# A change to a kernel

A Trainium2 kernel in Tile. Each change is traced through the code before it is run; then its result is given, and at the end why.

## The inputs

From the reference program:

~~~python
D_MODEL = 1024
BATCH = 1
SEQ = 1024
DEPTH = 1
DEC_BATCH = 8
DEC_SEQ = 1
PAST_LEN = 1024
PAGE_SIZE = 128
RW_HEADS = 8
RW_HEAD_DIM = 64
RW_WIDTH = RW_HEADS * RW_HEAD_DIM
DECAY_LORA = 64
AAA_LORA = 64
GATE_LORA = 128
RW_COLS = 3 * RW_WIDTH + DECAY_LORA + AAA_LORA + GATE_LORA
RW_SPLITS = (RW_WIDTH, 2 * RW_WIDTH, 3 * RW_WIDTH, 3 * RW_WIDTH + DECAY_LORA,
             3 * RW_WIDTH + DECAY_LORA + AAA_LORA)
GN_EPS = 64e-5
SWA_HEADS = 8
SWA_KV_HEADS = 2
SWA_GROUPS = SWA_HEADS // SWA_KV_HEADS
SWA_HEAD_DIM = 64
SWA_Q = SWA_HEADS * SWA_HEAD_DIM
SWA_KV = SWA_KV_HEADS * SWA_HEAD_DIM
WINDOW = 128
BLOCK = 128
ROPE_THETA = 500000.0
ROPE_DIM = SWA_HEAD_DIM // 4
MEM_LEN = 256
MEM_HEADS = 4
MEM_HEAD_DIM = 128
MEM_WIDTH = MEM_HEADS * MEM_HEAD_DIM
N_BRANCH = 3
D_FF = 4 * D_MODEL
NORM_EPS = 1e-5
IN_COLS = RW_COLS + SWA_Q + 2 * SWA_KV + MEM_WIDTH + N_BRANCH * D_MODEL
kernel_name = 'hybrid_rwkv7_swa_sink_memxattn_decode_step'
F32 = jnp.float32
~~~

## The kernel

This version passes the check below. Parts that the changes do not touch are left out, as marked.

~~~python
from contextlib import ExitStack
import numpy as np
import concourse.bass as bass
import concourse.tile as tile
from concourse import mybir
from concourse._compat import with_exitstack
F32 = mybir.dt.float32
F32R = mybir.dt.float32r
I32 = mybir.dt.int32
AF = mybir.ActivationFunctionType
ALU = mybir.AluOpType
AX = mybir.AxisListType
PSUM = bass.MemoryType.PSUM
DRAM = bass.MemoryType.DRAM
P = 128
T = 1024
NS = 8
NT = T + NS
D = 1024
KT = D // P
GR = [(0, 384), (384, 384), (768, 264)]
TT = [(i * P, P) for i in range(8)] + [(T, NS)]
RWC = 1792
NRT = RWC // P
Q0, K0, V0, X0, G0 = 1792, 2304, 2432, 2560, 3072
CH = 64
NC_ = T // CH
NEG = -1.0e30
HALF_E = 0.3032653298563167
MAGIC = float(0x5F3759DF)
HQ = NT // 4
CHAIN = {1: 0, 6: 0, 7: 0, 4: 0, 5: 1, 3: 1, 2: 2}
C_MU, C_W0, C_A0, C_KK, C_KA, C_RK, C_LW, C_LB, C_FN, C_QN, C_KN, C_XN, C_N = (
    0, 14, 18, 22, 26, 30, 34, 38, 42, 50, 51, 52, 53)
def consts():
# ... lines 36 to 38 left out
    le = (s[:, None] <= s[None, :]).astype(np.float32)
    half = np.concatenate([lt, le], axis=1)
    gmask = np.concatenate([half, half], axis=0)
    i = np.arange(P)[:, None]
    j = np.arange(2 * P)[None, :]
# ... lines 44 to 54 left out
    ang = (pos[None, :] * inv_freq[:, None]).astype(np.float64)
    cs, sn = np.cos(ang).astype(np.float32), np.sin(ang).astype(np.float32)
    rc = np.ones((P, NT), np.float32)
    rs = np.zeros((P, NT), np.float32)
    for h in (0, 64):
        rc[h:h + 8] = cs
        rc[h + 8:h + 16] = cs
        rs[h:h + 8] = -sn
        rs[h + 8:h + 16] = sn
# ... lines 64 to 69 left out
def segments(c0, n):
    out = []
    for g, (s, w) in enumerate(GR):
        a, b = max(c0, s), min(c0 + n, s + w)
        if a < b:
            out.append((g, a - s, a - c0, b - a))
    return out
@with_exitstack
def tile_step(ctx, tc, I, O):
    nc = tc.nc
    V, A, G, PE, SY = nc.vector, nc.scalar, nc.gpsimd, nc.tensor, nc.sync
    cnt = [0]
    def mk(pool, tag, shape, dt=F32, bufs=1):
        cnt[0] += 1
        return pool.tile(list(shape), dt, name=f"{tag}_{cnt[0]}", tag=tag, bufs=bufs)
    cp = ctx.enter_context(tc.tile_pool(name="cp", bufs=1, reuse_waits="tile"))
    ring = ctx.enter_context(tc.tile_pool(name="ring", bufs=1, reuse_waits="tile"))
    hp_, pm_ = ExitStack(), ExitStack()
    hp = hp_.enter_context(tc.tile_pool(name="h", bufs=1, side="right", reuse_waits="tile"))
    pm = pm_.enter_context(tc.tile_pool(name="pm", bufs=1, space=PSUM))
    dr = ctx.enter_context(tc.tile_pool(name="dr", bufs=1, space=DRAM))
    def mm_bank(shape=(P, 512)):
        return mk(pm, "mm", shape, bufs=3)
    def sm_bank(shape=(P, 512)):
        return mk(pm, "sm", shape, bufs=3)
    def cp_bank(shape=(P, 512)):
        return mk(pm, "cp", shape, bufs=2)
    def copy(eng, out, in_):
        if eng is A:
            A.activation(out, in_, AF.Copy)
        else:
            eng.tensor_copy(out, in_)
    def rsqrt(v, y, t):
        V.tensor_scalar(y.bitcast(I32), v.bitcast(I32), 1, None, op0=ALU.logical_shift_right)
        V.tensor_scalar(y.bitcast(I32), y.bitcast(I32), -1.0, MAGIC, op0=ALU.mult, op1=ALU.add)
        for _ in range(3):
            V.tensor_tensor(t, y, y, ALU.mult)
            V.scalar_tensor_tensor(t, t, -0.5, v, ALU.mult, ALU.mult)
            V.scalar_tensor_tensor(y, t, 1.5, y, ALU.add, ALU.mult)
    def const(name, shape):
        t = mk(cp, name, shape)
        SY.dma_start(t, I[name])
        return t
    ident = const("c_ident", [P, P])
    ones = mk(cp, "ones", [P, 1])
    V.memset(ones, 1.0)
    A.activation(mk(cp, "warm", [P, 1]), ones, AF.Square)
    def columns(rows):
        n = sum(r[1] for r in rows)
        vrow = mk(cp, f"vrow{n}", [n, P])
        at = 0
        for src, m, half in rows:
            if half:
                A.dma_start(vrow[at:at + m, 0:64], src)
                A.dma_start(vrow[at:at + m, 64:128], src)
            else:
                A.dma_start(vrow[at:at + m], src)
            at += m
# ... lines 128 to 133 left out
    def wload(src, a, n):
        st = mk(ring, "wst", [P, a, n], F32, 2)
        SY.dma_start(st, src)
        return st
    def wpiece(src, a, n, pool=None, tag="w", hbufs=2, eng=V, st=None):
        st = wload(src, a, n) if st is None else st
        hi = mk(pool or ring, tag + "h", [P, a, n], F32R, hbufs)
        lo = mk(pool or ring, tag + "l", [P, a, n], F32R, hbufs)
        with ExitStack() as held:
            for op in (hold.pop(0) if hold else ()):
                held.enter_context(tc.issue_after(op.ins))
            A.activation(hi, st, AF.Copy)
            last_lo[:] = [eng.tensor_tensor(lo, st, hi.bitcast(F32), ALU.subtract)]
        return hi, lo
    def dense(out, ws, xs, first=True, last=True):
        n = len(ws)
        for k in range(n):
            (wh, wl), (xh, xl) = ws[k], xs[k]
            PE.matmul(out, lhsT=wh, rhs=xh, start=first and k == 0, stop=False)
            PE.matmul(out, lhsT=wh, rhs=xl, start=False, stop=False)
            end = PE.matmul(out, lhsT=wl, rhs=xh, start=False, stop=last and k == n - 1)
        return end
    w_in = I["w_in"][0].rearrange("(k p) n -> p k n", p=P)
    h = [(mk(hp, f"hh{g}", [P, KT, w], F32R), mk(hp, f"hl{g}", [P, KT, w], F32R)) for g, (s, w) in enumerate(GR)]
    xT_d = mk(dr, "xT", [KT, P, NT])
    start = ExitStack()
    sp = start.enter_context(tc.tile_pool(name="start", bufs=1, reuse_waits="tile"))
    def norm_tile(pool, xt, rows, gain, on_act, put, bufs=3, fast=False):
        ss = mk(pool, "nss", [P, 3], F32, 3)
        sq, hn = mk(pool, "hsq", [P, D]), mk(pool, "hn", [P, D], F32, bufs)
        A.activation(sq[:rows], xt[:rows], AF.Square, accum_out=ss[:rows, 0:1])
        V.tensor_scalar(ss[:rows, 0:1], ss[:rows, 0:1], 1.0 / D, 1e-5, op0=ALU.mult, op1=ALU.add)
        rsqrt(ss[:rows, 0:1], ss[:rows, 1:2], ss[:rows, 2:3])
        (V if fast else G).tensor_tensor(hn[:rows], xt[:rows], gain[:rows], ALU.mult)
        if on_act:
            A.activation(hn[:rows], hn[:rows], AF.Copy, scale=ss[:rows, 1:2])
        else:
            V.tensor_scalar(hn[:rows], hn[:rows], ss[:rows, 1:2], None, op0=ALU.mult)
        for q in range(2):
            b = (sm_bank, cp_bank)[q]([P, 4, P])
            for k in range(4):
                PE.transpose(b[:, k, :rows], hn[:rows, (4 * q + k) * P:(4 * q + k + 1) * P], ident[:rows, :rows])
            put(b, q)
    def put_x(c0, n):
        def put(b, q):
            for g, off, boff, w in segments(c0, n):
                o = (slice(None), slice(4 * q, 4 * q + 4), slice(off, off + w))
                last[:] = (A.activation(h[g][0][o], b[:, :, boff:boff + w], AF.Copy),
                           V.tensor_tensor(h[g][1][o], b[:, :, boff:boff + w], h[g][0][o].bitcast(F32), ALU.subtract))
        return put
    xts, raw = [], []
    for i, (c0, n) in enumerate(TT):
        xt = mk(sp, "xin", [P, D], F32, 9)
        SY.dma_start(xt[:n], I["x_prompt"][0, c0:c0 + n, :] if c0 < T else I["x_sample"].rearrange("b s d -> (b s) d"))
        xts.append(xt)
        if i == 0:
# ... lines 190 to 194 left out
    last, pre = [], {}
    for i, (c0, n) in enumerate(TT):
        norm_tile(sp, xts[i], n, gmix, i in (1, 4, 7), put_x(c0, n), fast=i in (0, 1, 2))
        if i in (2, 5):
            c = 12 + len(pre)
            pre[c * P] = wpiece(None, KT, P, eng=(V, G)[1], st=raw[len(pre)])
    rows = [(I[n][0].rearrange("(a p) -> a p", p=P), m, False) for n, m in (
        ("rw_mu", 14), ("rw_w0", 4), ("rw_a0", 4), ("rw_k_k", 4), ("rw_k_a", 4))]
    rows.append((I["rw_r_k"][0].rearrange("(a h) d -> a (h d)", h=2), 4, False))
    rows += [(I[n][0].rearrange("(a p) -> a p", p=P), m, False) for n, m in (
        ("rw_ln_w", 4), ("rw_ln_b", 4), ("norm_ffn", 8))]
    rows += [(I["q_norm"], 1, True), (I["k_norm"], 1, True), (I["xq_norm"], 1, False)]
    pv = columns(rows)
    def col(c):
        return pv[:, c:c + 1]
    hsel = const("c_hsel", [P, 2])
    evs = [None, None]
    def in_proj(c0, evac):
        if not hold and evs[0] is not None:
            hold.append((evs[0],))
        w = pre.pop(c0, None) or wpiece(w_in[:, :, c0:c0 + P], KT, P, eng=G)
        for g, (s, n) in enumerate(GR):
            b = mm_bank([P, n])
            dense(b, [(w[0][:, k], w[1][:, k]) for k in range(KT)], [(h[g][0][:, k], h[g][1][:, k]) for k in range(KT)])
            op = evac(g, s, n, b)
        evs[:] = evs[1], op
    for (c0, n), xt in zip(TT, xts):
        xr = mk(sp, "xr", [P, KT, P], F32, 9)
        for q in range(2):
            b = (sm_bank, cp_bank)[q]([P, 4, P])
            for k in range(4):
                PE.transpose(b[:, k, :n], xt[:n, (4 * q + k) * P:(4 * q + k + 1) * P], ident[:n, :n])
# ... lines 227 to 231 left out
    def gates(n):
        for _ in range(min(n, len(todo))):
            i = todo.pop(0)
            def evac(g, s, w, b):
                gt = mk(hp, "gt", [P, w], F32, 2)
                op = A.activation(gt, b, AF.Tanh, scale=0.5)
                SY.dma_start(gate_d[i, :, s:s + w], gt)
                return op
            in_proj(G0 + i * P, evac)
# ... lines 241 to 244 left out
    b_d = mk(dr, "bsum", [8, 2, 2, 5, P])
    svec_d = mk(dr, "svec", [6, NS, 512])
    ys_d = mk(dr, "ysmp", [NS, 512])
    rw, rwa = ExitStack(), ExitStack()
    ra = rwa.enter_context(tc.tile_pool(name="rwkva", bufs=1, reuse_waits="tile"))
    rk = rw.enter_context(tc.tile_pool(name="rwkvk", bufs=1, side="right", reuse_waits="tile"))
    zl = mk(rk, "zl", [P, 9, NRT])
    shT = mk(ra, "shT", [P, NS, NRT])
    shr = mk(ra, "shr", [NS * NRT, P])
    SY.dma_start(shr, I["state_rwkv_shift"][0].rearrange("b (t p) -> (b t) p", p=P))
    b = sm_bank([P, NS, NRT])
    PE.transpose(b.rearrange("p a b -> p (a b)"), shr, ident[:NS * NRT, :NS * NRT])
    V.tensor_copy(shT, b)
    gmask = mk(rk, "gmask", [P, P])
    SY.dma_start(gmask, I["c_gmask"])
    xinit = mk(ra, "xinit", [P, 8, 32])
    SY.dma_start(xinit, I["c_xinit"])
    wr = mk(ra, "CK", [P, 2, 512])
    for i, nm in enumerate(("rw_w2", "rw_a2")):
        for o in (0, 64):
            SY.dma_start(wr[o:o + 64, i], I[nm][0])
    wh, wl = mk(ra, "lwh", [P, 2, 512], F32R), mk(ra, "lwl", [P, 512], F32R)
    A.activation(wh, wr, AF.Copy)
    for i in range(2):
        hs = slice(i * 64, i * 64 + 64)
        V.tensor_tensor(wl[hs], wr[hs, i], wh[hs, i].bitcast(F32), ALU.subtract)
    g2 = mk(rk, "g2", [P, 512])
    SY.dma_start(g2, I["rw_g2"][0])
    hw0 = mk(rk, "hw0", [P, 12])
    V.tensor_scalar(hw0[:, 0:8], pv[:, C_W0:C_W0 + 8], 0.5, None, op0=ALU.mult)
    V.tensor_scalar(hw0[:, 8:12], pv[:, C_KA:C_KA + 4], -1.0, 1.0, op0=ALU.mult, op1=ALU.add)
    one64 = mk(rk, "one64", [P, CH])
    V.memset(one64, 1.0)
    bvs = mk(cp, "bvs", [P, 4, NS])
    gs = mk(cp, "gs", [P, 4, NS])
    states = [[mk(rk, f"st{j}{i}", [P, P]) for i in range(2)] for j in range(4)]
    for j in range(4):
        for i in range(2):
            G.memset(states[j][i], 0.0)
    def rw_proj(mt, out):
        z = mk(ra, "z", [P, NT + 1])
        G.memset(z[:, 0:1], 0.0)
        def evac(g, s, n, b):
            return A.activation(z[:, 1 + s:1 + s + n], b, AF.Copy)
        in_proj(mt * P, evac)
        G.tensor_copy(zl[:, :, mt], z[:, T:T + 9])
        V.tensor_tensor(out[:, 0:T], z[:, 0:T], z[:, 1:T + 1], ALU.subtract)
        V.tensor_tensor(out[:, T:NT], shT[:, :, mt], z[:, T + 1:NT + 1], ALU.subtract)
        V.scalar_tensor_tensor(out, out, col(C_MU + mt), z[:, 1:NT + 1], ALU.mult, ALU.add)
    wd = mk(ra, "AT", [P, NT])
    rw_proj(12, wd)
    A.activation(wd[0:64], wd[0:64], AF.Tanh)
    wx = [mk(ra, f"lx{i}", [P, NT], F32R) for i in range(2)]
    for i in range(2):
        hs, ls = slice(i * 64, i * 64 + 64), slice(64 - i * 64, 128 - i * 64)
        A.activation(wx[i][hs], wd[hs], AF.Copy)
        V.tensor_tensor(wx[i][ls], wd[hs], wx[i][hs].bitcast(F32), ALU.subtract)
    sg = mk(rk, "sg", [P, NT])
    rw_proj(13, sg)
    A.activation(sg, sg, AF.Tanh, scale=0.5)
    V.tensor_scalar(sg, sg, 0.5, 0.5, op0=ALU.mult, op1=ALU.add)
    def pair_proj(j):
        for mt in (4 + j, j, 8 + j):
            zs = mk(ra, "zso", [P, NT])
            rw_proj(mt, zs)
            SY.dma_start(zs_d[mt], zs)
    pair_proj(0)
    mem_ = ExitStack()
    sp = mem_.enter_context(tc.tile_pool(name="mem", bufs=1, side="right", reuse_waits="tile"))
    def put_mem(t):
        def put(b, q):
            o = (slice(None), slice(4 * q, 4 * q + 4), slice(t * P, t * P + P))
            A.activation(hm[0][o], b, AF.Copy)
            V.tensor_tensor(hm[1][o], b, hm[0][o].bitcast(F32), ALU.subtract)
        return put
# ... lines 320 to 331 left out
    for hf in range(2):
# ... lines 333 to 339 left out
        for mt in range(2):
            if hf == 0:
# ... lines 342 to 348 left out
                V.tensor_tensor(mkn, bb[mt].rearrange("p (a b) -> p a b", a=4),
                                ss[:, 1].unsqueeze(2).to_broadcast([P, 4, P]), ALU.mult)
                V.tensor_tensor(mkn, mkn, xkg.unsqueeze(1).to_broadcast([P, 4, P]), ALU.mult)
                G.dma_start(O[6][0, 0, mt * P:(mt + 1) * P], mkn)
                G.dma_start(mk_d[mt], mkn)
            else:
                mvt = mk(sp, "mvt", [P, 512], F32, 2)
                A.activation(mvt, bb[mt], AF.Copy)
# ... lines 357 to 360 left out
    rp = rw.enter_context(tc.tile_pool(name="rwkvb", bufs=1, side="right", reuse_waits="tile"))
    W, Q4, HN = T // 2, T // 4, NC_ // 2
    WS = W + 2 * NS
    def unit(jj, q):
        u = 4 * jj + q
        t0 = Q4 * q
        end = q == 3
        n = WS if end else W
        tag = f'{jj}{q}'
        pr = slice(2 * jj, 2 * jj + 2)
        js = [slice((2 * jj + e) * P, (2 * jj + e + 1) * P) for e in range(2)]
        spans = [[slice(e * Q4, e * Q4 + Q4)] + ([slice(W + e * NS, W + e * NS + NS)] if end else []) for e in range(2)]
        banks = [(0, W, [(e, slice(e * Q4, e * Q4 + Q4), slice(t0, t0 + Q4)) for e in range(2)])]
        if end:
            banks.append((W, 2 * NS, [(e, slice(e * NS, e * NS + NS), slice(T, NT)) for e in range(2)]))
        zr, zk, zv = [mk(ra, nm, [P, WS]) for nm in ("zr", "zk", "zv")]
        for t, mt in ((zk, 4), (zr, 0), (zv, 8)):
            z = zs_d[mt + 2 * jj:mt + 2 * jj + 2].rearrange("j p n -> p j n")
            SY.dma_start(t[:, 0:W].rearrange("p (j n) -> p j n", j=2), z[:, :, t0:t0 + Q4])
            if end:
                SY.dma_start(t[:, W:n].rearrange("p (j n) -> p j n", j=2), z[:, :, T:NT])
        lw, aa = mk(ra, "lw", [P, WS]), mk(ra, "aa", [P, WS])
        for s, w, cols in banks:
            for x, t in enumerate((lw, aa)):
                hs = slice(x * 64, x * 64 + 64)
                b = sm_bank([P, w])
                for e, c, ts in cols:
                    PE.matmul(b[:, c], lhsT=wh[:, x, js[e]], rhs=wx[x][:, ts], start=True, stop=False)
                    PE.matmul(b[:, c], lhsT=wl[hs, js[e]], rhs=wx[x][hs, ts], start=False, stop=True)
                for e, c, ts in cols:
                    i = 4 * x + 2 * jj + e
                    A.activation(t[:, s + c.start:s + c.stop], b[:, c], AF.Tanh, bias=hw0[:, i:i + 1], scale=0.5)
        V.tensor_scalar(lw[:, :n], lw[:, :n], -HALF_E, -HALF_E, op0=ALU.mult, op1=ALU.add)
        V.tensor_scalar(aa[:, :n], aa[:, :n], 0.5, 0.5, op0=ALU.mult, op1=ALU.add)
        if end:
            sv = mk(ra, "sv", [P, 2, 6, NS])
            A.activation(sv[:, :, 1], lw[:, W:n].rearrange("p (j n) -> p j n", j=2), AF.Exp)
        for c in range(HN):
            cs = slice(c * CH, c * CH + CH)
            V.tensor_tensor_scan(lw[:, cs], one64, lw[:, cs], 0.0, ALU.mult, ALU.add)
        kk, tmp = mk(ra, "kk", [P, WS]), mk(ra, "tmp", [P, WS])
        for e in range(2):
            for c in spans[e]:
                A.activation(tmp[:, c], zk[:, c], AF.Square, scale=col(C_KK + 2 * jj + e))
                A.activation(kk[:, c], zk[:, c], AF.Copy, scale=col(C_KK + 2 * jj + e))
        tl = [(i * P, P) for i in range(4)] + ([(W, 2 * NS)] if end else [])
        sb = sm_bank([P, 2, 2, 5])
        for i, (c0, w) in enumerate(tl):
            PE.matmul(sb[:w, 0, :, i], lhsT=tmp[:, c0:c0 + w], rhs=hsel, start=True, stop=True)
        sn = mk(ra, "sn", [P, 4, 2, 5])
        V.tensor_scalar(sn[:, 0, :, 0:4], sb[:, 0, :, 0:4], 1e-24, None, op0=ALU.max)
        G.memset(sn[:, 0, :, 4], 1.0)
        G.memset(sn[:, 3, :, 4], 0.0)
        if end:
            V.tensor_scalar(sn[0:2 * NS, 0, :, 4], sb[0:2 * NS, 0, :, 4], 1e-24, None, op0=ALU.max)
        rsqrt(sn[:, 0], sn[:, 2], sn[:, 1])
        for e in range(2):
            i = 2 * jj + e
            for c in spans[e]:
                V.tensor_scalar(tmp[:, c], aa[:, c], col(C_KA + i), hw0[:, 8 + i:9 + i], op0=ALU.mult, op1=ALU.add)
        V.tensor_tensor(zk[:, :n], zk[:, :n], tmp[:, :n], ALU.mult)
        for e in range(2):
            for c in spans[e]:
                V.scalar_tensor_tensor(tmp[:, c], zr[:, c], col(C_RK + 2 * jj + e), zk[:, c], ALU.mult, ALU.mult)
        for i, (c0, w) in enumerate(tl):
            PE.matmul(sb[:w, 1, :, i], lhsT=tmp[:, c0:c0 + w], rhs=hsel, start=True, stop=True)
        V.tensor_copy(sn[:, 3, :, 0:4], sb[:, 1, :, 0:4])
# ... lines 428 to 430 left out
        PE.transpose(b, sn[:, 2:4].rearrange("p a h i -> p (a h i)"), ident)
        snt = mk(ra, "shr", [20, P])
        A.activation(snt, b, AF.Copy)
        SY.dma_start(b_d[u].rearrange("a h i t -> (a h i) t"), snt)
        rn, bv = mk(ra, "rn", [P, WS]), mk(rp, "bv", [P, WS], F32, 2)
        for i, t in enumerate((rn, bv)):
            for hh in range(2):
                SY.dma_start(t[hh * 64:hh * 64 + 64, :n],
                             b_d[u, i, hh].rearrange("i t -> (i t)")[:n].partition_broadcast(64))
        V.tensor_tensor(kk[:, :n], kk[:, :n], rn[:, :n], ALU.mult)
        V.tensor_tensor(bv[:, :n], bv[:, :n], zv[:, :n], ALU.mult)
        V.tensor_tensor(aa[:, :n], aa[:, :n], kk[:, :n], ALU.mult)
        if end:
# ... lines 444 to 447 left out
            PE.transpose(b, sv.rearrange("p e a b -> p (e a b)"), ident)
            svt = mk(ra, "shr", [NS * NRT, P])[0:12 * NS]
            A.activation(svt, b, AF.Copy)
            for e in range(2):
                SY.dma_start(svec_d.rearrange("a b n -> (a b) n")[:, js[e]], svt[e * 6 * NS:(e + 1) * 6 * NS])
        def ch(t):
            return t[:, 0:W].rearrange("p (c t) -> p c t", t=CH)
        gc = mk(rp, "gc", [P, HN], F32, 2)
        ex = tmp[:, 0:HN * (CH + 1)].rearrange("p (c t) -> p c t", c=HN)
        G.memset(ex[:, :, 0:1], 1.0)
        A.activation(ex[:, :, 1:CH + 1], ch(lw), AF.Exp)
        A.activation(lw[:, 0:W], lw[:, 0:W], AF.Exp, scale=-1.0)
        G.tensor_copy(gc, ex[:, :, CH])
        BR, CK = mk(rp, "BR", [P, HN, 2, CH], F32, 2), mk(ra, "CK", [P, HN, 2, CH])
        V.scalar_tensor_tensor(BR[:, :, 0], ch(kk), -1.0, ex[:, :, 0:CH], ALU.mult, ALU.mult)
        V.tensor_tensor(CK[:, :, 0], ch(aa), ch(lw), ALU.mult)
        V.tensor_tensor(BR[:, :, 1], ch(zr), ex[:, :, 1:CH + 1], ALU.mult)
        V.tensor_tensor(CK[:, :, 1], ch(zk), ch(lw), ALU.mult)
        yield
        GM = mk(rp, "GM", [P, HN, 2, P], F32, 2)
        for c4 in range(2):
            bb = [sm_bank([P, 4, P]), sm_bank([P, 4, P])]
            for i in range(4):
                for hh in range(2):
                    hs = slice(hh * 64, hh * 64 + 64)
                    PE.matmul(bb[hh][:, i], lhsT=CK[hs, 4 * c4 + i].rearrange("p a t -> p (a t)"),
                              rhs=BR[hs, 4 * c4 + i].rearrange("p a t -> p (a t)"), start=True, stop=True)
            for hh in range(2):
                V.tensor_tensor(GM[:, 4 * c4:4 * c4 + 4, hh], bb[hh], gmask.unsqueeze(1).to_broadcast([P, 4, P]), ALU.mult)
        gm = GM.rearrange("p c h t -> p (c h) t")
        for k in range(2):
            ks = slice(32 * k, 32 * k + 32)
            SY.dma_start(a_d[u, :, k].rearrange("m s t -> s m t"), gm[ks, :, ks])
        for x in range(2):
            xs_ = slice(4 * x, 4 * x + 4)
            G.tensor_tensor(CK[:, xs_].rearrange("p c a t -> p c (a t)"), CK[:, xs_].rearrange("p c a t -> p c (a t)"),
                            gc[:, xs_].unsqueeze(2).to_broadcast([P, 4, P]), ALU.mult)
        CKT, UV = mk(rp, "CKT", [P, HN, P], F32, 2), mk(rp, "UV", [P, HN, P], F32, 2)
        for x in range(2):
            b = sm_bank([P, 4, P])
            for i in range(4):
                PE.transpose(b[:, i], CK[:, 4 * x + i].rearrange("p a t -> p (a t)"), ident)
            A.activation(CKT[:, 4 * x:4 * x + 4], b, AF.Copy)
        b = sm_bank([P, 4, P])
        for i in range(4):
            PE.transpose(b[:, i], zv[:, i * P:(i + 1) * P], ident)
        for par in range(2):
            A.activation(UV[64:128].rearrange("p (c e) v -> p c e v", e=2)[:, :, par], b[par * 64:par * 64 + 64], AF.Copy)
        XW = mk(rp, "XW", [64, 16, 32])
        V.transpose(XW[32:64], gm[0:32, :, 32:64])
        AT = mk(ra, "AT", [P, NT])[:, :1024].rearrange("p (s t) -> p s t", t=32)
        SY.dma_start(AT, a_d[u].rearrange("m k s t -> (m k) s t").unsqueeze(0).to_broadcast([4, 32, 32, 32]))
        X = mk(rp, "X", [P, 8, 32])
        V.tensor_copy(X, xinit)
        for s in range(31):
            r, w = s // 4 + 1, 31 - s
            xt = mk(ra, "xt", [P, 80])
            o = xt[:, :r * w].rearrange("p (a b) -> p a b", b=w)
            V.tensor_tensor(o, X[:, 0:r, s:s + 1].to_broadcast([P, r, w]), AT[:, s:s + 1, s + 1:].to_broadcast([P, r, w]),
                            ALU.mult)
            V.tensor_tensor(X[:, 0:r, s + 1:], X[:, 0:r, s + 1:], o, ALU.add)
        yield
        SY.dma_start(x_d[u].rearrange("m k (c q) t -> q (m k) c t", q=4), X)
        for k in range(2):
            ks = slice(32 * k, 32 * k + 32)
            SY.dma_start(gm[ks, :, ks], x_d[u, :, k].rearrange("m c t -> c m t"))
        V.transpose(XW[0:32], gm[0:32, :, 0:32])
        XP = mk(rp, "Y", [32, 16, 32])
        for x in range(2):
            b = cp_bank([64, 8, 64])
            for i in range(8):
                two = slice(2 * i, 2 * i + 2)
                if x == 0:
                    PE.matmul(b[:, i], lhsT=XW[32:64, two].rearrange("p m t -> p (m t)"), rhs=gm[32:64, two, 32:64],
                              start=True, stop=True)
                else:
                    PE.matmul(b[:, i], lhsT=XW[0:32, two].rearrange("p m t -> p (m t)"), rhs=XP[:, two],
                              start=True, stop=True)
            for k in range(2):
                o = gm[0:32, k::2, 32:64] if x else XP[:, k::2]
                A.activation(o, b[32 * k:32 * k + 32, :, 32 * k:32 * k + 32], AF.Copy)
        Y = mk(rp, "Y", [P, 4, P])
        UVc = UV.rearrange("p (e c) v -> p e c v", e=2)
        Yc = Y.rearrange("p (e i) v -> p e i v", e=2)
        both = [(e, hh, slice(hh * 64, hh * 64 + 64)) for e in range(2) for hh in range(2)]
        for cc in range(4):
            ST = [states[2 * jj + e] for e in range(2)]
            S, S2 = [t[cc % 2] for t in ST], [t[(cc + 1) % 2] for t in ST]
            cs = [cc, 4 + cc]
            pp = cp_bank([P, 2, P])
            for e in range(2):
                PE.matmul(pp[:, e], lhsT=BR[:, cs[e]].rearrange("p a t -> p (a t)"), rhs=S[e], start=e == 0, stop=True,
                          skip_group_check=e > 0)
            for e, hh, hs in both:
                PE.matmul(pp[0:64, e, hs], lhsT=GM[64:128, cs[e], hh, 0:64], rhs=UV[64:128, cs[e], hs], start=False,
                          stop=True, skip_group_check=True)
            pt = mk(rp, "pt", [64, 2, P], F32, 2)
            A.activation(pt, pp[0:64], AF.Copy)
            pz = cp_bank([P, 512])
            pu, ps = pz[0:64, 0:2 * P].rearrange("p (e v) -> p e v", e=2), pz[:, 2 * P:3 * P].rearrange("p (e v) -> p e v", e=2)
            for e, hh, hs in both:
                PE.matmul(pu[:, e, hs], lhsT=GM[0:64, cs[e], hh, 0:64], rhs=pt[:, e, hs], start=True, stop=True)
            A.activation(UVc[0:64, :, cc], pu, AF.Copy)
            for e, hh, hs in both:
                PE.matmul(ps[hs, e], lhsT=CKT[:, cs[e], hs], rhs=UV[:, cs[e], hs], start=True, stop=True)
            for e, hh, hs in both:
                V.scalar_tensor_tensor(S2[e][hs, hs], S[e][hs, hs], gc[hs, cs[e]:cs[e] + 1], ps[hs, e], ALU.mult, ALU.add)
            for e, hh, hs in both:
                PE.matmul(pp[64:128, e, hs], lhsT=GM[:, cs[e], hh, 64:128], rhs=UV[:, cs[e], hs], start=False, stop=True,
                          skip_group_check=True)
            A.activation(Yc[(cc % 2) * 64:(cc % 2) * 64 + 64, :, cc // 2], pp[64:128], AF.Copy)
        if end:
            b = cp_bank([P, 2, P])
            for e in range(2):
                PE.transpose(b[:, e], states[2 * jj + e][0], ident)
            so = mk(rp, "so", [P, 2, 64])
            for hh in range(2):
                hs = slice(hh * 64, hh * 64 + 64)
                A.activation(so[hs], b[hs, :, hs], AF.Copy)
            for e in range(2):
                i = 4 * jj + 2 * e
                SY.dma_start(O[2][0, 0, i:i + 2].rearrange("h v k -> (h v) k"), so[:, e])
        st = mk(rp, "gst", [P, 8, 6])
        ag = mk(rp, "gag", [P, 8, 2])
        for i in range(8):
            V.bn_stats(st[:, i], Y[:, i // 2, (i % 2) * 64:(i % 2) * 64 + 64])
            V.bn_aggr(ag[:, i], st[:, i])
        vv = mk(rp, "gvv", [P, 3, 8])
        V.tensor_scalar(vv[:, 0], ag[:, :, 1], 64e-5, None, op0=ALU.add)
        rsqrt(vv[:, 0], vv[:, 1], vv[:, 2])
        for i in range(8):
            ys = Y[:, i // 2, (i % 2) * 64:(i % 2) * 64 + 64]
            V.tensor_scalar(ys, ys, ag[:, i, 0:1], vv[:, 1, i:i + 1], op0=ALU.subtract, op1=ALU.mult)
        b = cp_bank([P, 4, P])
        for i in range(4):
            PE.transpose(b[:, i], Y[:, i], ident)
        b = b.rearrange("p a t -> p (a t)")
        for e in range(2):
            c = spans[e][0]
            V.scalar_tensor_tensor(bv[:, c], b[:, c], col(C_LW + 2 * jj + e), bv[:, c], ALU.mult, ALU.add)
        for s, w, cols in banks:
            b = cp_bank([P, w])
            for e, c, ts in cols:
                PE.matmul(b[:, c], lhsT=g2[:, js[e]], rhs=sg[:, ts], start=True, stop=True)
            if s == 0:
                for e, c, ts in cols:
                    V.scalar_tensor_tensor(bv[:, c], bv[:, c], col(C_LB + 2 * jj + e), b[:, c], ALU.add, ALU.mult)
            else:
                V.tensor_copy(gs[:, pr], b.rearrange("p (j n) -> p j n", j=2))
        st = SY.dma_start(oa_d[pr, :, t0:t0 + Q4].rearrange("j p n -> p j n"), bv[:, 0:W].rearrange("p (j n) -> p j n", j=2))
        with tc.issue_after(st.ins):
            for i, nm in enumerate(("cache_swa_k", "cache_swa_v")):
                SY.dma_start(O[10 + i][0, u, 0:P - 1], I[nm][0, u, 1:P])
    def flush(gen):
        for _ in gen:
            pass
    units = [unit(jj, q) for jj in range(2) for q in range(4)]
    FILL = [lambda: pair_proj(2), lambda: pair_proj(3)] + [lambda i=i: gates((2, 2, 2, 2, 2)[i]) for i in range(5)]
    next(units[0])
# ... lines 607 to 620 left out
    xa = ms_.enter_context(tc.tile_pool(name="xatta", bufs=1, reuse_waits="tile"))
    xs, xsqs = mk(xa, "xs", [P, NS, 4]), mk(xa, "xsqs", [P, NS, 4])
    def xhead(hd):
# ... lines 624 to 626 left out
        def evac(g, s, n, b):
            A.activation(xsq[:, s:s + n], b, AF.Square)
            return A.activation(xg[:, s:s + n], b, AF.Copy, scale=col(C_XN))
        in_proj(X0 + hd * P, evac)
        A.activation(xh, xg, AF.Copy)
        V.tensor_tensor(xl, xg, xh.bitcast(F32), ALU.subtract)
        G.tensor_copy(xs[:, :, hd], xg[:, T:NT])
        G.tensor_copy(xsqs[:, :, hd], xsq[:, T:NT])
        sb = sm_bank([P, 8])
        for i in range(8):
            PE.matmul(sb[:, i:i + 1], lhsT=xsq[:, i * P:(i + 1) * P], rhs=ones, start=True, stop=True)
        sn = mk(xa, "xsn", [P, 4, 8], F32, 4)
        V.tensor_scalar(sn[:, 0], sb, 1.0 / P, 1e-5, op0=ALU.mult, op1=ALU.add)
        rsqrt(sn[:, 0], sn[:, 1], sn[:, 2])
        V.tensor_scalar(sn[:, 1], sn[:, 1], P ** -0.5, None, op0=ALU.mult)
        V.tensor_scalar(sn[:, 3], sn[:, 1], -1.0, None, op0=ALU.mult)
        return xh, xl, sn
    gates(1)
    heads = [xhead(0)]
    flush(prev)
    heads += [xhead(hd) for hd in range(1, 4)]
    gates(1)
    b = sm_bank([9 * NRT, P])
    PE.transpose(b, zl.rearrange("p a b -> p (a b)"), ident)
    zlt = mk(rp, "zlt", [9 * NRT, P])
    V.tensor_copy(zlt, b)
    G.dma_start(O[3].rearrange("a b (t p) -> (a b t) p", p=P), zlt[0:NRT])
    G.dma_start(O[9].rearrange("a b (t p) -> (a b t) p", p=P), zlt[NRT:])
    rw.close()
    smp_ = ExitStack()
    xm = smp_.enter_context(tc.tile_pool(name="xsmp", bufs=1, side="right", reuse_waits="tile"))
    xp = ms_.enter_context(tc.tile_pool(name="xattb", bufs=1, side="right", reuse_waits="tile"))
    def xunit(hd, u, xh, xl, sn):
        b = cp_bank([P, 2, 256])
        for a in range(2):
            ts = slice((2 * u + a) * P, (2 * u + a + 1) * P)
            pins[0] = dense(b[:, a], [(xh[:, ts], xl[:, ts])], [(mkT[0][:, hd], mkT[1][:, hd])])
        mx = mk(xp, "mx", [P, 4, 2], F32, 6)
        pins[1] = V.tensor_reduce(mx[:, 0], b, AX.X, ALU.max)
        V.tensor_tensor(mx[:, 1], mx[:, 0], sn[:, 3, 2 * u:2 * u + 2], ALU.mult)
        e = mk(xp, "e", [P, 2, 256], F32, 5)
        for a in range(2):
            A.activation(e[:, a], b[:, a], AF.Exp, bias=mx[:, 1, a:a + 1], scale=sn[:, 1, 2 * u + a:2 * u + a + 1],
                         accum_out=mx[:, 2, a:a + 1])
        V.reciprocal(mx[:, 3], mx[:, 2])
        for a in range(2):
# ... lines 673 to 689 left out
    def skewed(units, lag=(0, 1, 2)):
        live, now = [], 0
        def advance():
            for q in list(live):
                if now - q[1] in lag and next(q[0], "end") == "end":
                    live.remove(q)
        for g in units:
# ... lines 697 to 717 left out
    def rwkv_sample():
# ... lines 719 to 726 left out
        def bk(i):
            return vec[:, i].unsqueeze(1).to_broadcast([P, 8, 64])
        for q in range(4):
            vs = slice(8 * q, 8 * q + 8)
# ... lines 731 to 737 left out
            V.tensor_scalar(sa[:, 0, vs], sa[:, 0, vs], -1.0, None, op0=ALU.mult)
            V.tensor_tensor(tb, sa[:, 0, vs].unsqueeze(2).to_broadcast([P, 8, 64]), bk(5), ALU.mult)
            V.tensor_tensor(S0, S0, tb, ALU.add)
            yield
            G.tensor_tensor(tb, vec[:, 3, vs].unsqueeze(2).to_broadcast([P, 8, 64]), bk(2), ALU.mult)
            G.tensor_tensor(S0, S0, tb, ALU.add)
            SY.dma_start(st_out[:, vs], S0)
# ... lines 745 to 749 left out
        Y = mk(xm, "kc", [NS, 512], F32, 5)
        SY.dma_start(Y, ys_d)
        st = mk(xm, "gst", [NS, 8, 6])
        ag = mk(xm, "gag", [NS, 8, 2])
        for i in range(8):
            V.bn_stats(st[:, i], Y[:, i * 64:i * 64 + 64])
            V.bn_aggr(ag[:, i], st[:, i])
        vv = mk(xm, "gvv", [NS, 3, 8])
        V.tensor_scalar(vv[:, 0], ag[:, :, 1], 64e-5, None, op0=ALU.add)
# ... lines 759 to 771 left out
    def xunits():
        for hd in range(4):
            for u in range(4):
                yield xunit(hd, u, *heads[hd])
                side_step(smp, 1)
            gates((1, 1, 1, 1)[hd])
    def xsample():
# ... lines 779 to 783 left out
        sb = sm_bank([32, 1])
        PE.matmul(sb, lhsT=xsqs.rearrange("p b h -> p (b h)"), rhs=ones, start=True, stop=True)
        sv = mk(xm, "xssv", [32, 8])
        V.tensor_scalar(sv[:, 0:1], sb, 1.0 / P, 1e-5, op0=ALU.mult, op1=ALU.add)
# ... lines 788 to 812 left out
        A.activation(es, b, AF.Exp, bias=sv[:, 4:5], scale=sv[:, 1:2], accum_out=sv[:, 5:6])
# ... lines 814 to 822 left out
        for i in range(NS):
            for mt in range(2):
# ... lines 825 to 831 left out
                if mt == 0:
                    V.tensor_copy(ocs[:, :, i], b)
                else:
                    V.tensor_tensor(ocs[:, :, i], ocs[:, :, i], b, ALU.add)
        SY.dma_start(oc_d[:, :, T:NT].rearrange("h p n -> p h n"), ocs)
    def both():
        r, x = rwkv_sample(), xsample()
        for _ in r:
            next(x, None)
            yield
            next(x, None)
            yield
        for _ in x:
            yield
    smp = both()
    pins = [None, None]
    def side_step(gen, n=1):
        with tc.issue_after(pins[0].ins), tc.issue_after(pins[1].ins):
            for _ in range(n):
                next(gen, None)
# ... lines 852 to 855 left out
    ba = swe.enter_context(tc.tile_pool(name="swaa", bufs=1, reuse_waits="tile"))
    bp = sw.enter_context(tc.tile_pool(name="swab", bufs=1, side="right", reuse_waits="tile"))
# ... lines 858 to 871 left out
    def rope(t):
        for hh in (0, 64):
            SY.dma_start(rot[hh:hh + 8], t[hh + 8:hh + 16])
            SY.dma_start(rot[hh + 8:hh + 16], t[hh:hh + 8])
        V.tensor_tensor(rot, rot, rsn, ALU.mult)
        V.tensor_tensor(t, t, rc, ALU.mult)
        V.tensor_tensor(t, t, rot, ALU.add)
    def head_norm(sq, ntile, post):
        sb = sm_bank([P, 9, 2])
        for i, (c0, n) in enumerate(TT[:ntile]):
            PE.matmul(sb[:n, i], lhsT=sq[:, c0:c0 + n], rhs=hsel, start=True, stop=True)
        sn = mk(bp, "sn", [P, 3, 9, 2], F32, 2)
# ... lines 884 to 891 left out
    def evac_k(g, s, n, b):
        A.activation(ksq[:, s:s + n], b, AF.Square)
        return A.activation(kf[:, s:s + n], b, AF.Copy, scale=col(C_KN))
    in_proj(K0, evac_k)
    sn = head_norm(ksq, 9, 1.0)
    for q in range(3):
        tl = TT[4 * q:4 * q + 4]
        c0, n = tl[0][0], sum(w for _, w in tl)
        b = sm_bank([P, 512])
        for i, (s, w) in enumerate(tl):
            for hh in range(2):
                PE.matmul(b[hh * 64:hh * 64 + 64, s - c0:s - c0 + w],
                          lhsT=sn[:w, 4 * q + i, hh:hh + 1].to_broadcast([w, 64]), rhs=ident[:w, :w], start=True, stop=True)
        V.tensor_tensor(kf[:, c0:c0 + n], kf[:, c0:c0 + n], b[:, :n], ALU.mult)
    rope(kf)
    KH, KL = mk(bp, "KH", [P, 2, T], F32R), mk(bp, "KL", [P, 2, T], F32R)
# ... lines 908 to 916 left out
    def evac_v(g, s, n, b):
        return A.activation(vf[:, s:s + n], b, AF.Copy)
    in_proj(V0, evac_v)
    G.tensor_copy(vn, vf[:, T:NT])
    VB = mk(bp, "VB", [P, 8, 2, 2, 64], F32R)
# ... lines 922 to 940 left out
    V.tensor_copy(stail, b)
    for i, nm in enumerate(("cache_swa_k", "cache_swa_v")):
        G.dma_start(O[10 + i][0, :, P - 1].rearrange("b a d -> b (a d)"), stail[:, i])
    qs, qss = mk(bp, "qs", [P, NS, 4]), mk(bp, "qss", [P, NS, 4])
    def qtile(j):
        kv = j // 2
        qf, qsq = mk(ba, "qf", [P, NT], F32, 2), mk(ba, "qsq", [P, NT])
        def evac(g, s, n, b):
            A.activation(qsq[:, s:s + n], b, AF.Square)
            return A.activation(qf[:, s:s + n], b, AF.Copy, scale=col(C_QN))
# ... lines 951 to 953 left out
        QH = mk(bp, "QH", [P, 2, T], F32R, 2)
# ... lines 955 to 965 left out
    def qunit(j, n, QH, sn, nsn, ob):
        kv = j // 2
        k0 = max(0, n - 1) * P
        b = cp_bank([P, 2, 256])
        for a in range(2):
            qc = slice(n * P, n * P + P)
# ... lines 972 to 1008 left out
    def qunits():
        tiles = [qtile(0)]
        for j in range(4):
            if j < 3:
                tiles.append(qtile(j + 1))
            else:
                flush(smp)
                swe.close()
                ep.append(early.enter_context(tc.tile_pool(name="branch", bufs=1, reuse_waits="tile")))
# ... lines 1018 to 1074 left out
        A.activation(s, s, AF.Exp, bias=rw_[:, 5:6], accum_out=rw_[:, 6:7])
# ... lines 1076 to 1111 left out
    def split_out(pool, d, x=""):
        oh, ol = [mk(pool, f"o{c}{x}", [P, 4, NT], F32R) for c in "hl"]
        for j in range(4):
            st = mk(ring, "wst", [P, NT], F32, 2)
            SY.dma_start(st, d[j])
            with tc.issue_after(pins[1].ins):
                A.activation(oh[:, j], st, AF.Copy)
                V.tensor_tensor(ol[:, j], st, oh[:, j].bitcast(F32), ALU.subtract)
        return oh, ol
# ... lines 1121 to 1126 left out
    mp = br_.enter_context(tc.tile_pool(name="merge", bufs=1, reuse_waits="tile"))
# ... lines 1128 to 1131 left out
    mg = mg_.enter_context(tc.tile_pool(name="merged", bufs=1, side="right", reuse_waits="tile"))
# ... lines 1133 to 1160 left out
    def sbuf(name, side=None):
        st = ctx.enter_context(ExitStack())
        return st, st.enter_context(tc.tile_pool(name=name, bufs=1, side=side, reuse_waits="tile"))
    pz = ctx.enter_context(tc.tile_pool(name="pz", bufs=1, space=PSUM))
    cb = [sbuf("cb0")[1], None]
    pp = sbuf("pp")[1]
    def bank(c):
        return mk(pz, f"z{c}", [P, 2, 512], bufs=1 if c else 2)
    def low(lo, x, hi):
        V.tensor_tensor(lo, x, hi.bitcast(F32), ALU.subtract)
    def parts(t):
        return t.rearrange("p (l s n) -> p l s n", l=2, s=2)
    right = {}
    def factor(key, s, i, x):
        hi, lo = mk(cb[s], f"h{i}", [P, HQ], F32R, 4), mk(cb[s], f"l{i}", [P, HQ], F32R, 4)
        A.activation(hi, x, AF.Copy)
        low(lo, x, hi)
        right[key, s, i] = hi, lo
    def sums(b11, b12, b21, b22, t1, t2, eng):
        eng.tensor_tensor(t1, b12, b11, ALU.subtract)
        eng.tensor_tensor(t2, b22, t1, ALU.subtract)
        eng.tensor_tensor(b12, b22, b12, ALU.subtract)
        return {1: b11, 5: t1, 6: t2, 2: b21, 3: b22, 7: b12, 4: b21}
    def put_all(f, put, eng):
        for i in (1, 5, 6, 2, 3, 7, 4):
            if i == 4:
                eng.tensor_tensor(f[4], f[2], f[6], ALU.subtract)
            put(i, f[i])
# ... lines 1189 to 1231 left out
        def norm(m):
            V.scalar_tensor_tensor(x[m], x[m], col(C_FN + m), rb, ALU.mult, ALU.mult)
        def blocks(k):
            return [x[m][:, l] for m in (k, k + 4) for l in range(2)]
# ... lines 1236 to 1275 left out
    def ubt(shape=(P, 2, HQ)):
        cnt_u[0] += 1
        return mk(ub[cnt_u[0] % len(ub)], "ub", shape, F32, 4)
# ... lines 1279 to 1290 left out
        at = [0]
        def add(u, i, x, y, op):
            s = ws[u, i] = mk(pp, "sw", [P, len(keys(u)), P], F32, 3)
            k = 0
            for q in raw[u]:
                v, w = [block(q, *z) if type(z) is tuple else None for z in (x, y)]
                n = (v if v is not None else w).shape[1]
                v, w = [z[:, k:k + n] if b is None else b for z, b in ((x, v), (y, w))]
                G.tensor_tensor(s[:, k:k + n], v, w, op)
                k += n
        def segs(t, u, x):
            if type(x) is not tuple:
                return [(t, x)]
            out, k = [], 0
            for b in raw[u]:
                v = block(b, *x)
                out.append((t[:, k:k + v.shape[1]], v))
                k += v.shape[1]
            return out
# ... lines 1310 to 1344 left out
        def release(u, i):
            free.append(left[u, i][1])
            fill()
# ... lines 1348 to 1367 left out
    def load_up(u):
        t = [mk(*((wsx[1], "wsx") if u % 2 else (ring, "wst")), [P, KT, P], F32, 2) for _ in range(2)]
        for i in range(2):
            SY.dma_start(t[i], wup[:, :, (2 * u + i) * P:(2 * u + i + 1) * P])
        return [t]
    def done_up(u, i, z, ss):
# ... lines 1374 to 1389 left out
        if ss.stop == 2:
            SY.dma_start(parts(u_d[2 * u + a])[:, l], us[u, i])
    def feed(r, early=False):
        b = []
        for j in range(2):
            for l in range(2):
                b.append(ubt())
                SY.dma_start(b[-1], parts(u_d[2 * r + j])[:, l])
        t1, t2 = [mk(tf[1], "tf", [P, 2, HQ], F32, 4) if early else ubt() for _ in range(2)]
        feeds[r] = sums(*b, t1, t2, G)
    def feed_put(r):
        def put(i, x):
            for s in range(2):
                factor(("u", r), s, i, x[:, s])
        return put
    def after_up(u, i):
        if u == 13 and i == 4:
            feed(0, True)
            feed(1, True)
        if u == 15:
            for r in range(2):
                f = feeds[r]
                feed_put(r)(i, f[i])
                if i == 2:
                    G.tensor_tensor(f[4], f[2], f[6], ALU.subtract)
    norm = second_norm(1)
    def lead(n):
        if n in (1, 4):
            next(norm)
        if n == 5:
            for _ in norm:
                pass
            wo1_.close()
            ub.append(sbuf("ub2")[1])
            wsx[:] = sbuf("wsx")
            tf[:] = sbuf("tf", "right")
# ... lines 1426 to 1431 left out
    def load_x1(n):
        if len(x1) == 2:
            for st in (tf[0], up_, pb_):
                st.close()
            dp.append(sbuf("down1", "right")[1])
            ub.append(sbuf("ub3", "right")[1])
        for m in range(len(x1), len(x1) + n):
            x1.append(mk(dp[-1], f"x{m}", [P, NT]))
            SY.dma_start(x1[m], x1_d[m])
    SZ = (2, 3, 3, 3, 3, 2)
    pairs = [range(sum(SZ[:c]), sum(SZ[:c + 1])) for c in range(len(SZ))]
    def load_dn(u):
        r, c = pairs[u // 4], u % 4 * 256
        t = [mk(ring, "wst", [P, 4, 256], F32, 2)]
        SY.dma_start(t[0], wdn[:, 2 * r[0]:2 * r[0] + 4, c:c + 256])
        if len(r) == 3:
            t.append(mk(dp[1], "wx", [P, 2, 256], F32, 2))
            SY.dma_start(t[1], wdn[:, 2 * r[2]:2 * r[2] + 2, c:c + 256])
        return t
    def done_dn(u, i, z, ss):
        a, l = {1: (0, 0), 2: (0, 0), 5: (1, 1), 7: (1, 1), 6: (0, 1), 3: (0, 1), 4: (1, 0)}[i]
        c = parts(x1[2 * (u % 4) + a])[:, l]
        V.tensor_tensor(c, z, c, ALU.add)
    fq = []
    def feeding(r):
        feed(r)
        f = feeds[r]
        for i in (1, 5, 6, 2, 3, 7, 4):
            if i == 4:
                G.tensor_tensor(f[4], f[2], f[6], ALU.subtract)
            feed_put(r)(i, f[i])
            yield True
# ... lines 1464 to 1506 left out
_INS = ["x_prompt", "x_sample", "state_rwkv", "state_rwkv_shift", "cache_swa_k", "cache_swa_v", "cache_mem_k",
# ... lines 1508 to 1510 left out
_OUTS = [(1, 1024, 1024), (8, 1, 1024), (1, 1, 8, 64, 64), (1, 1, 1792), (1, 1, 128, 2, 64), (1, 1, 128, 2, 64),
         (1, 1, 256, 4, 128), (1, 1, 256, 4, 128), (1, 8, 8, 64, 64), (1, 8, 1792), (1, 8, 128, 2, 64),
         (1, 8, 128, 2, 64)]
def kernel(**inputs):
# ... lines 1515 to 1518 left out
    for name, a in list({n: inputs[n] for n in _INS}.items()) + list(consts().items()):
        a = np.ascontiguousarray(a)
        arrays[f"in_{name}"] = a
        ins[name] = nc.dram_tensor(f"in_{name}", a.shape, mybir.dt.from_np(a.dtype), kind="ExternalInput").ap()
    for i, shape in enumerate(_OUTS):
        outs.append(nc.dram_tensor(f"out_{i}", shape, F32, kind="ExternalOutput").ap())
# ... lines 1525 to 1529 left out
~~~

## The check

Each version is built for the chip and then run in the instruction-level simulator with its race detector on. The run must end, and the outputs must be finite and agree with the reference within bounds. A version can fail by a data race, a semaphore race, a deadlock, NaN or inf, wrong values, a read of memory that it has not written, or a refusal by the build. The simulator fills memory that was never written with NaN and refuses most reads of bytes that still belong to an earlier tile. Tile gives a tile its slot at its first write; tiles of one tag take their slots in the order in which the code first writes them, while other ready work may be reordered; a deadlock over slots is found when the kernel is built.

## Change 1, to the kernel above

~~~diff
--- before.py
+++ after.py
@@ -263,18 +263,17 @@
     for i, nm in enumerate(("rw_w2", "rw_a2")):
         for o in (0, 64):
             SY.dma_start(wr[o:o + 64, i], I[nm][0])
-    wh, wl = mk(ra, "lwh", [P, 2, 512], F32R), mk(ra, "lwl", [P, 512], F32R)
+    wh, wl = mk(ra, "lwh", [P, 2, 512], F32R), mk(ra, "lwl", [P, 2, 512], F32R)
     A.activation(wh, wr, AF.Copy)
     for i in range(2):
-        hs = slice(i * 64, i * 64 + 64)
-        V.tensor_tensor(wl[hs], wr[hs, i], wh[hs, i].bitcast(F32), ALU.subtract)
+        hs, ls = slice(i * 64, i * 64 + 64), slice(64 - i * 64, 128 - i * 64)
+        V.tensor_tensor(wl[hs, i], wr[hs, i], wh[hs, i].bitcast(F32), ALU.subtract)
+        V.tensor_tensor(wl[ls, i], wr[ls, i], wr[ls, i], ALU.subtract)
     g2 = mk(rk, "g2", [P, 512])
     SY.dma_start(g2, I["rw_g2"][0])
     hw0 = mk(rk, "hw0", [P, 12])
     V.tensor_scalar(hw0[:, 0:8], pv[:, C_W0:C_W0 + 8], 0.5, None, op0=ALU.mult)
     V.tensor_scalar(hw0[:, 8:12], pv[:, C_KA:C_KA + 4], -1.0, 1.0, op0=ALU.mult, op1=ALU.add)
-    one64 = mk(rk, "one64", [P, CH])
-    V.memset(one64, 1.0)
     bvs = mk(cp, "bvs", [P, 4, NS])
     gs = mk(cp, "gs", [P, 4, NS])
     states = [[mk(rk, f"st{j}{i}", [P, P]) for i in range(2)] for j in range(4)]
@@ -382,11 +381,10 @@
         lw, aa = mk(ra, "lw", [P, WS]), mk(ra, "aa", [P, WS])
         for s, w, cols in banks:
             for x, t in enumerate((lw, aa)):
-                hs = slice(x * 64, x * 64 + 64)
                 b = sm_bank([P, w])
                 for e, c, ts in cols:
                     PE.matmul(b[:, c], lhsT=wh[:, x, js[e]], rhs=wx[x][:, ts], start=True, stop=False)
-                    PE.matmul(b[:, c], lhsT=wl[hs, js[e]], rhs=wx[x][hs, ts], start=False, stop=True)
+                    PE.matmul(b[:, c], lhsT=wl[:, x, js[e]], rhs=wx[x][:, ts], start=False, stop=True)
                 for e, c, ts in cols:
                     i = 4 * x + 2 * jj + e
                     A.activation(t[:, s + c.start:s + c.stop], b[:, c], AF.Tanh, bias=hw0[:, i:i + 1], scale=0.5)
@@ -397,7 +395,7 @@
             A.activation(sv[:, :, 1], lw[:, W:n].rearrange("p (j n) -> p j n", j=2), AF.Exp)
         for c in range(HN):
             cs = slice(c * CH, c * CH + CH)
-            V.tensor_tensor_scan(lw[:, cs], one64, lw[:, cs], 0.0, ALU.mult, ALU.add)
+            V.tensor_tensor_scan(lw[:, cs], ones.to_broadcast([P, CH]), lw[:, cs], 0.0, ALU.mult, ALU.add)
         kk, tmp = mk(ra, "kk", [P, WS]), mk(ra, "tmp", [P, WS])
         for e in range(2):
             for c in spans[e]:
@@ -514,48 +512,54 @@
         V.transpose(XW[0:32], gm[0:32, :, 0:32])
         XP = mk(rp, "Y", [32, 16, 32])
         for x in range(2):
-            b = cp_bank([64, 8, 64])
+            b = cp_bank([P, 4, 64])
             for i in range(8):
                 two = slice(2 * i, 2 * i + 2)
+                o = b[i % 2 * 64:i % 2 * 64 + 64, i // 2]
                 if x == 0:
-                    PE.matmul(b[:, i], lhsT=XW[32:64, two].rearrange("p m t -> p (m t)"), rhs=gm[32:64, two, 32:64],
+                    PE.matmul(o, lhsT=XW[32:64, two].rearrange("p m t -> p (m t)"), rhs=gm[32:64, two, 32:64],
                               start=True, stop=True)
                 else:
-                    PE.matmul(b[:, i], lhsT=XW[0:32, two].rearrange("p m t -> p (m t)"), rhs=XP[:, two],
+                    PE.matmul(o, lhsT=XW[0:32, two].rearrange("p m t -> p (m t)"), rhs=XP[:, two],
                               start=True, stop=True)
-            for k in range(2):
-                o = gm[0:32, k::2, 32:64] if x else XP[:, k::2]
-                A.activation(o, b[32 * k:32 * k + 32, :, 32 * k:32 * k + 32], AF.Copy)
+            for k in range(4):
+                o = gm[0:32, k::4, 32:64] if x else XP[:, k::4]
+                A.activation(o, b[32 * k:32 * k + 32, :, k % 2 * 32:k % 2 * 32 + 32], AF.Copy)
         Y = mk(rp, "Y", [P, 4, P])
         UVc = UV.rearrange("p (e c) v -> p e c v", e=2)
         Yc = Y.rearrange("p (e i) v -> p e i v", e=2)
-        both = [(e, hh, slice(hh * 64, hh * 64 + 64)) for e in range(2) for hh in range(2)]
+        half = [slice(0, 64), slice(64, 128)]
+        both = [(e, hh, half[hh]) for hh in range(2) for e in range(2)]
         for cc in range(4):
             ST = [states[2 * jj + e] for e in range(2)]
             S, S2 = [t[cc % 2] for t in ST], [t[(cc + 1) % 2] for t in ST]
             cs = [cc, 4 + cc]
             pp = cp_bank([P, 2, P])
-            for e in range(2):
-                PE.matmul(pp[:, e], lhsT=BR[:, cs[e]].rearrange("p a t -> p (a t)"), rhs=S[e], start=e == 0, stop=True,
-                          skip_group_check=e > 0)
+            PE.matmul(pp[:, 0], lhsT=BR[:, cs[0]].rearrange("p a t -> p (a t)"), rhs=S[0], start=True, stop=True)
+            for a in range(2):
+                PE.matmul(pp[half[1 - a], 1], lhsT=BR[:, cs[1], a], rhs=S[1], start=False, stop=True, skip_group_check=True)
             for e, hh, hs in both:
-                PE.matmul(pp[0:64, e, hs], lhsT=GM[64:128, cs[e], hh, 0:64], rhs=UV[64:128, cs[e], hs], start=False,
+                PE.matmul(pp[half[e], e, hs], lhsT=GM[64:128, cs[e], hh, 0:64], rhs=UV[64:128, cs[e], hs], start=False,
                           stop=True, skip_group_check=True)
             pt = mk(rp, "pt", [64, 2, P], F32, 2)
-            A.activation(pt, pp[0:64], AF.Copy)
+            for e in range(2):
+                A.activation(pt[:, e], pp[half[e], e], AF.Copy)
             pz = cp_bank([P, 512])
-            pu, ps = pz[0:64, 0:2 * P].rearrange("p (e v) -> p e v", e=2), pz[:, 2 * P:3 * P].rearrange("p (e v) -> p e v", e=2)
+            pu, ps = pz[:, 0:P], pz[:, 2 * P:3 * P].rearrange("p (e v) -> p e v", e=2)
             for e, hh, hs in both:
-                PE.matmul(pu[:, e, hs], lhsT=GM[0:64, cs[e], hh, 0:64], rhs=pt[:, e, hs], start=True, stop=True)
-            A.activation(UVc[0:64, :, cc], pu, AF.Copy)
-            for e, hh, hs in both:
-                PE.matmul(ps[hs, e], lhsT=CKT[:, cs[e], hs], rhs=UV[:, cs[e], hs], start=True, stop=True)
+                PE.matmul(pu[half[e], hs], lhsT=GM[0:64, cs[e], hh, 0:64], rhs=pt[:, e, hs], start=True, stop=True)
+            for e in range(2):
+                A.activation(UVc[0:64, e, cc], pu[half[e]], AF.Copy)
+            for e in range(2):
+                for hh, hs in enumerate(half):
+                    PE.matmul(ps[hs, e], lhsT=CKT[:, cs[e], hs], rhs=UV[:, cs[e], hs], start=True, stop=True)
             for e, hh, hs in both:
                 V.scalar_tensor_tensor(S2[e][hs, hs], S[e][hs, hs], gc[hs, cs[e]:cs[e] + 1], ps[hs, e], ALU.mult, ALU.add)
             for e, hh, hs in both:
-                PE.matmul(pp[64:128, e, hs], lhsT=GM[:, cs[e], hh, 64:128], rhs=UV[:, cs[e], hs], start=False, stop=True,
+                PE.matmul(pp[half[1 - e], e, hs], lhsT=GM[:, cs[e], hh, 64:128], rhs=UV[:, cs[e], hs], start=False, stop=True,
                           skip_group_check=True)
-            A.activation(Yc[(cc % 2) * 64:(cc % 2) * 64 + 64, :, cc // 2], pp[64:128], AF.Copy)
+            for e in range(2):
+                A.activation(Yc[half[cc % 2], e, cc // 2], pp[half[1 - e], e], AF.Copy)
         if end:
             b = cp_bank([P, 2, P])
             for e in range(2):
@@ -648,7 +652,7 @@
     gates(1)
     b = sm_bank([9 * NRT, P])
     PE.transpose(b, zl.rearrange("p a b -> p (a b)"), ident)
-    zlt = mk(rp, "zlt", [9 * NRT, P])
+    zlt = mk(rp, "X", [9 * NRT, P])
     V.tensor_copy(zlt, b)
     G.dma_start(O[3].rearrange("a b (t p) -> (a b t) p", p=P), zlt[0:NRT])
     G.dma_start(O[9].rearrange("a b (t p) -> (a b t) p", p=P), zlt[NRT:])
~~~

### Trace

1. The hunks, in order.
 - `lwl`: [P, 512] becomes [P, 2, 512], F32R, in `ra`. Each `i` gets a second write, `wr - wr`, on the other 64 partitions. `one64` goes from `rk`.
 - Decay matmuls: the low product uses all 128 partitions of `wl[:, x]` and `wx[x]`.
 - Scan: `one64` becomes `ones.to_broadcast([P, CH])`.
 - `XP` section: the bank is [P, 4, 64] instead of [64, 8, 64]; four copies replace two.
 - Chunk loop: `e=1` has its halves swapped in `pp`; `pu` is stacked by partition; the copies are split by `e`; `both` is reordered.
 - `zlt`: takes tag `X` in `rp`.

2. Is `wl` fully written? For i=0, `hs`=0:64 and `ls`=64:128; for i=1 they are 64:128 and 0:64. All 128 partitions of both planes get a value. The operand `wr[ls, i]` is loaded by `for o in (0, 64): SY.dma_start(wr[o:o + 64, i], ...)`, so finite x minus x gives 0. Both inputs of each VectorE instruction start on the same partition.

3. Is the low product still the same sum? Before: `wl[hs]` times `wx[x][hs]`. Now the other 64 rows add 0 times `wx[x][ls]`, which `V.tensor_tensor(wx[i][ls], wd[hs], ...)` writes with finite values. The sum is unchanged. Per column group, start=True on `wh` is followed by start=False on `wl` before the next `e` starts, so no other group clears the bits midway.

4. Scan operand. `ones` is [P, 1], set by `V.memset(ones, 1.0)`, in `cp` for the whole kernel; the broadcast reads 1.0 for 64 steps. Both SBUF inputs start on partition 0. No printed line still names `one64`. In `unit`, the removed `hs` is assigned again by later loops (`for hh in range(2): hs = ...`) before any printed use. Lines 428 to 430 and 444 to 447 are left out.

5. Space. `lwl` grows 2048 bytes per partition in `ra`; `one64` returns 256 in `rk` and `zlt` 512 in `rp`. The net growth is at most 1280 to 2048 bytes depending on where the peak lies; the total cannot be formed from the printed lines.

6. `XP` mapping. Matmul `i` covers m=2i and 2i+1, and goes to partitions `i % 2 * 64` on, slot `i // 2`.
 - i=0: partitions 0:64, slot 0. Diagonal blocks: rows 0:32 with columns 0:32 (m=0), rows 32:64 with columns 32:64 (m=1).
 - i=3: partitions 64:128, slot 1, m=6 and 7.
 - i=7: partitions 64:128, slot 3, m=14 and 15.
 Copy k reads partitions 32k on, columns `k % 2 * 32`, into `k::4`. k=2, slot 1 gives m=6; k=3, slot 3 gives m=15. Each matches. Both sides are [32, 4, 32].

7. Bank rules there. Each matmul is start=True with no accumulation, so clearing bits harms no data. In one bank all row tiles agree: 32:64 for x=0, 0:32 for x=1; only the column tile alternates between 0 and 64. The Trainium skill's PSUM page says different column tiles may write one bank at once and different row tiles may not, so no collision arises here. The four copies together read only written blocks.

8. `pp` for cc=0, cs=[0, 4]. First, `pp[:, 0]` with start=True and M=128 clears the whole bank's bits in all four quadrants and writes columns 0:128. Then a=0 writes `pp[64:128, 1]` and a=1 writes `pp[0:64, 1]`, start=False. Does start=False add to stale data? Columns 128:256 have clear bits after the first matmul, so they overwrite and set them; the two writes are on different quadrants, so neither sets the other's bits. This needs the first matmul to precede: all lie in one tile and one bank on TensorE, whose matmuls the skill's TensorE page gives in program order, and Tile keeps queue order for a same-bank pair within a tensor.

9. Halves. The B rows (a=0) are rows 0:64 for e=0 and 64:128 for e=1, that is `half[e]`. The GM accumulation targets `pp[half[e], e, hs]`, and `pt[:, e]` copies `pp[half[e], e]`. The R rows are `half[1 - e]`: the last accumulation and the `Yc` copy use `half[1 - e]`. Consistent for both e. For cc=3, cs=[3, 7] and `Yc[half[1], e, 1]` is the right place; each copy is [64, 128].

10. Row tiles in `pp`: K=128 matmuls, then K=64 on rows 64:128 for all four, then K=128 again. The four K=64 ones share a row tile, and a full-height matmul overlaps each in rows wherever it shares its column tile, so two disjoint row tiles never write this bank side by side.

11. `pz`. `pu` has four writes: (0:64, 0:64), (64:128, 0:64), (0:64, 64:128), (64:128, 64:128), each start=True, nothing accumulating. The copies `UVc[0:64, e, cc]` take `pu[half[e]]`, [64, 128] each. Reads therefore touch only written bytes.

12. Does the split open a bank conflict? `ps[hs, 0]` needs only the e=0 copy by data, so TensorE could write `pz` while ScalarE still reads `pu[64:128]` for e=1. The skill makes that a PSUM_COLLISION in one bank and quadrant. Both accesses lie in the one tile `pz`, and Tile serializes any same-bank pair of two engines within a tensor, so the `ps` matmul waits for the e=1 copy issued before it. The `pt` and `Yc` copies of `pp` are ordered against TensorE in the same way.

13. `ps` start=True clears bits under `pu`, already finished. `ps[hs, e]` keeps its order and columns: 256:384 viewed as 2 by 64. The last `pp` accumulations find their bits set by step 8, since `pu` and `ps` are in another `cp` buffer. `S2` reads one PSUM input.

14. `zlt` as tag `X`: [126, 128] F32 is 512 bytes against `X`'s 1024, so the slot does not grow. It is first written after `flush(prev)`. The last unit's `X` is read by the DMA `SY.dma_start(x_d[u]..., X)`, which waits on nothing of `zlt`; the slot is released then and `zlt` waits on it. No cycle forms; lines 607 to 620, which drive the other units, are left out. `rw.close()` follows both `zlt` DMAs.

15. Weighing: no fault was found. The riskiest new access is the `ps` write beside the e=1 read of `pu` in one bank, closed by both being slices of `pz = cp_bank([P, 512])`, which Tile serializes. What remains is the unformed space total for `ra` and the legality of the 32-row, 64-column tile at column 64. The forecast is a pass.

Verdict before the run: it passes the check (chance of passing: 84 in 100).

### Result

The version passed the check.

## Why change 1 passed

A near version failed with a data race:

~~~text
PsumBankConflict: PSUM bank conflict (core 0): PE WRITE(cp_355_2270) and the earlier PE WRITE(cp_355_2270) both use PSUM bank 3, partitions 0-31, and nothing orders them: the earlier instruction is PE instruction #1286 and engine PE is only synchronized with PE instructions through #1269. PSUM collision: two Tensor Engine matmuls from different row tiles (stationary operands at SBUF partitions 0 and 64, tiling mode 64x64) write the same PSUM bank quadrant (partitions 0-63 and 0-63) without ordering. The PE array runs different row tiles of one tiling mode concurrently; on trn2 this is NRT error 1004 (PSUM_COLLISION) at 4 or more fp32 columns per matmul and silently wrong sums at 1-2 columns. [cut]
~~~

From that version to this one (the hunks that bear on the fault; 3 others are left out):

~~~diff
--- before.py
+++ after.py
@@ -275,9 +275,7 @@
     V.tensor_scalar(hw0[:, 0:8], pv[:, C_W0:C_W0 + 8], 0.5, None, op0=ALU.mult)
     V.tensor_scalar(hw0[:, 8:12], pv[:, C_KA:C_KA + 4], -1.0, 1.0, op0=ALU.mult, op1=ALU.add)
-    one64 = mk(rk, "one64", [P, CH])
-    V.memset(one64, 1.0)
     bvs = mk(cp, "bvs", [P, 4, NS])
     gs = mk(cp, "gs", [P, 4, NS])
-    states = [[mk(rk, f"st{j}{i}", [P, 64]) for i in range(2)] for j in range(4)]
+    states = [[mk(rk, f"st{j}{i}", [P, P]) for i in range(2)] for j in range(4)]
     for j in range(4):
         for i in range(2):
@@ -538,10 +536,7 @@
             cs = [cc, 4 + cc]
             pp = cp_bank([P, 2, P])
-            for hh in range(2):
-                hs = half[hh]
-                for a in range(2):
-                    for e in range(2):
-                        PE.matmul(pp[half[a ^ e], e, hs], lhsT=BR[hs, cs[e], a], rhs=S[e][hs], start=hh == 0 and e == 0,
-                                  stop=True, skip_group_check=True)
+            PE.matmul(pp[:, 0], lhsT=BR[:, cs[0]].rearrange("p a t -> p (a t)"), rhs=S[0], start=True, stop=True)
+            for a in range(2):
+                PE.matmul(pp[half[1 - a], 1], lhsT=BR[:, cs[1], a], rhs=S[1], start=False, stop=True, skip_group_check=True)
             for e, hh, hs in both:
                 PE.matmul(pp[half[e], e, hs], lhsT=GM[64:128, cs[e], hh, 0:64], rhs=UV[64:128, cs[e], hs], start=False,
@@ -559,6 +554,6 @@
                 for hh, hs in enumerate(half):
                     PE.matmul(ps[hs, e], lhsT=CKT[:, cs[e], hs], rhs=UV[:, cs[e], hs], start=True, stop=True)
-            for e in range(2):
-                V.scalar_tensor_tensor(S2[e], S[e], gc[:, cs[e]:cs[e] + 1], ps[:, e], ALU.mult, ALU.add)
+            for e, hh, hs in both:
+                V.scalar_tensor_tensor(S2[e][hs, hs], S[e][hs, hs], gc[hs, cs[e]:cs[e] + 1], ps[hs, e], ALU.mult, ALU.add)
             for e, hh, hs in both:
                 PE.matmul(pp[half[1 - e], e, hs], lhsT=GM[:, cs[e], hh, 64:128], rhs=UV[:, cs[e], hs], start=False, stop=True,
~~~

The place easiest to break is the bank `pp`. The PSUM page and the message give the rule: TensorE matmuls from different row tiles may not write one bank and quadrant at the same time, and queue order on the engine does not prevent it.

The near version halved the state product over K: `lhsT=BR[hs, cs[e], a], rhs=S[e][hs]`, with `hs = half[hh]`. For e=0, a=0 the two trips wrote `pp[half[0], 0, half[0]]` from stationary partitions 0 and `pp[half[0], 0, half[1]]` from 64. The columns differ, but the bank is one, and both write partitions 0-63. That fits the message's "SBUF partitions 0 and 64, tiling mode 64x64". It is the likely pair, since the message gives no source lines.

In the passing version `PE.matmul(pp[:, 0], ...)` and the `a` loop use all 128 rows with `rhs=S[0]` and `rhs=S[1]`. This works because the states are [P, P], zeroed by `G.memset`, and updated only at `[hs, hs]`. The next writes to `pp` all take `GM[64:128, ...]`, one row tile, and the last take `GM[:, ...]`, full height. No two disjoint row tiles therefore write `pp`. The start flag on `pp[:, 0]` clears the bank first, so the start=False writes for e=1 overwrite.

The trace in hindsight. The forecast was right. Step 10 decided it, listing the row heights K=128, K=64 on rows 64:128, then K=128 in `pp`; step 8 covers the cleared bits. Step 10 rests on the inference that a full-height matmul does not run beside a 64-row tile whose rows it overlaps; the simulator accepts it. Steps 4 and 14 rest partly on left-out lines. The pass settles for the build and the simulator the two doubts of step 15: the space total in `ra`, and the 32-row, 64-column tile at column 64. The chip was not run.

To carry over. When a matmul is split over K or its outputs are moved between partition halves, list the stationary start partition and height of every matmul that writes each PSUM bank and quadrant: two disjoint row tiles of one tiling mode there, with nothing to order them, can collide even at different columns.
